# A change to a kernel

A Trainium2 kernel in raw Bass. Each change is traced through the code before it is run; then its result is given, and at the end why.

## The inputs

From the reference program:

~~~python
D_MODEL = 1024
BATCH = 1
SEQ = 2048
DEPTH = 1
DEC_BATCH = 1
DEC_SEQ = 32
PAST_LEN = 4096
CHUNK = 64
Q_BLOCK = 2 * CHUNK
HEAD_DIM = 64
D_R = D_MODEL // 2
D_F = D_MODEL - D_R
D_MIX = D_R + D_F
RWKV_HEADS = D_R // HEAD_DIM
FOX_HEADS = D_F // HEAD_DIM
DECAY_LORA = 64
A_LORA = 64
G_LORA = 128
RWKV_COLS = 3 * D_R + DECAY_LORA + A_LORA + G_LORA
FOX_COLS = 3 * D_F + FOX_HEADS + D_F
IN_COLS = RWKV_COLS + FOX_COLS
SHIFT = 2
N_EXPERTS = 32
N_GROUPS = 4
EXPERTS_PER_GROUP = N_EXPERTS // N_GROUPS
TOP_K = 2
D_EXPERT = D_MODEL // 2
MOE_BLOCK = 128
ALPHA = (2 * DEPTH) ** 0.25
BETA = (8 * DEPTH) ** -0.25
FORGET_BIAS = 3.0
LN_EPS = 1e-5
GN_EPS = 64e-5
QK_EPS = 1e-6
SCALE = HEAD_DIM ** -0.5
kernel_name = 'hybrid_rwkv7_fox_grouped_moe_stream_step'
~~~

The reference program's inputs, by name, type and shape:

~~~text
x_prompt: float32 [1, 2048, 1024]
x_sample: float32 [1, 32, 1024]
cache_fox_k: float32 [1, 1, 4096, 8, 64]
cache_fox_v: float32 [1, 1, 4096, 8, 64]
cache_fox_logf: float32 [1, 1, 4096, 8]
state_rwkv: float32 [1, 1, 8, 64, 64]
state_rwkv_shift: float32 [1, 1, 1, 1792]
w_in: float32 [1, 1024, 3848]
rwkv_mu: float32 [1, 1792]
rwkv_w0: float32 [1, 512]
rwkv_w2: float32 [1, 64, 512]
rwkv_a0: float32 [1, 512]
rwkv_a2: float32 [1, 64, 512]
rwkv_g2: float32 [1, 128, 512]
rwkv_k_k: float32 [1, 512]
rwkv_k_a: float32 [1, 512]
rwkv_r_k: float32 [1, 8, 64]
rwkv_lnx_w: float32 [1, 512]
rwkv_lnx_b: float32 [1, 512]
fox_b_f: float32 [1, 8]
fox_q_g: float32 [1, 64]
fox_k_g: float32 [1, 64]
w_out: float32 [1, 1024, 1024]
ln1_g: float32 [1, 1024]
ln1_b: float32 [1, 1024]
ln2_g: float32 [1, 1024]
ln2_b: float32 [1, 1024]
router_w: float32 [1024, 32]
router_b: float32 [32]
moe_w1: float32 [1, 32, 1024, 512]
moe_w3: float32 [1, 32, 1024, 512]
moe_w2: float32 [1, 32, 512, 1024]
~~~

## The kernel

This version passes the check below. Parts that the changes do not touch are left out, as marked.

~~~python
from contextlib import ExitStack
import concourse.bass as bass
from concourse import mybir
F32 = mybir.dt.float32
I32 = mybir.dt.int32
U32 = mybir.dt.uint32
ALU = mybir.AluOpType
ACT = mybir.ActivationFunctionType
AX_X = mybir.AxisListType.X
P = 128
D = 1024
KD = D // P
# ... lines 13 to 15 left out
NT = SEQ // P
TILES = NT + 1
ROWS = TILES * P
# ... lines 19 to 26 left out
EXPERTS = 32
# ... lines 28 to 52 left out
    def after(self, name, t):
        return self.sem, (t + self.ahead) * len(self.names) + self.names.index(name) + 1
def hold(eng, sem):
    eng.sem_inc(sem, 1)
def begin_stores(eng, stored, per_tile=16):
# ... lines 58 to 61 left out
        for slot in (0, 1):
            tile(2 * j + slot, slot, j)
    tile(NT, 0, NT // 2, **last)
def constants(nc, ctx):
# ... lines 66 to 71 left out
    ident, ones, upto, before, after = (sb(n, [P, P]) for n in ("ident", "ones", "upto", "before", "after"))
# ... lines 73 to 75 left out
    sb("expert", [P, TILES, 2])
    sb("logits", [P, TILES, EXPERTS])
    sb("gate", [P, TILES, 2])
    sb("rank", [P, TILES, 2])
    sb("counts", [P, EXPERTS])
    sb("row", [P, TILES, 2], I32)
# ... lines 82 to 95 left out
    with nc.Block() as block:
        @block.gpsimd
        def _(pool):
# ... lines 99 to 102 left out
            for out, back, op, col, row, base, fill in shapes:
                count = step(pool.memset(out[:, :], back))
                if op is not None:
# ... lines 106 to 120 left out
def fox_projection(nc, io, keep):
    with ExitStack() as ctx:
        def sb(name, shape, dt=F32):
            return ctx.enter_context(nc.sbuf_tensor(name, shape, dt))
        def sem(name):
            return ctx.enter_context(nc.semaphore(name))
        psum = [ctx.enter_context(nc.psum_tensor(f"fp{b}", [P, 512], F32)) for b in range(8)]
        X, Q, K, V, G, S, T = psum[0:2], psum[2], psum[3], psum[4], psum[5], psum[6], psum[7]
# ... lines 129 to 148 left out
        weights_loaded = sem("f_weights_loaded")
# ... lines 150 to 166 left out
        def _(sp):
# ... lines 168 to 170 left out
            with nc.allow_non_contiguous_dma(reason="small rows for all partitions"):
                sp.dma_start(bf[:, :], io["fox_b_f"].broadcast_to([P, HEADS])).then_inc(weights_loaded, 16)
                sp.dma_start(qg[:, :], io["fox_q_g"].broadcast_to([P, DH])).then_inc(weights_loaded, 16)
                sp.dma_start(kg[:, :], io["fox_k_g"].broadcast_to([P, DH])).then_inc(weights_loaded, 16)
# ... lines 175 to 300 left out
        def _(eng):
# ... lines 302 to 304 left out
            eng.wait_ge(weights_loaded, 48)
# ... lines 306 to 359 left out
C = 64
LEVELS = 6
def rwkv(nc, io, keep):
    semaphores = []
    with ExitStack() as ctx:
        def sb(name, shape, dt=F32):
            return ctx.enter_context(nc.sbuf_tensor(name, shape, dt))
# ... lines 367 to 408 left out
        weights_loaded = sem("r_weights_loaded")
# ... lines 410 to 473 left out
        def _(sp):
# ... lines 475 to 480 left out
            with nc.allow_non_contiguous_dma(reason="vectors of parameters, channels in rows"):
# ... lines 482 to 487 left out
                for dst, src in loads:
                    sp.dma_start(dst, src).then_inc(weights_loaded, 16)
# ... lines 490 to 578 left out
        def _(eng):
# ... lines 580 to 680 left out
            def prepare(u, slot, turn_no):
# ... lines 682 to 686 left out
                eng.wait_ge(weights_loaded, 16 * 11)
# ... lines 688 to 694 left out
            def turned_products(t, n):
# ... lines 696 to 701 left out
                lo = C // 2 if n == LEVELS else 0
                for e, c, p in CROSSED:
                    h = half_of(c)
                    mm = eng.matmul(CA[h, e, p * C + lo:(p + 1) * C], mab[h, e, p, :], XT[h, e, p, lo:C], start=True, stop=True)
                mm.then_inc(*pe.done(f"t{n}"))
            def products(t, n):
# ... lines 708 to 712 left out
                lo = C // 2 if n == LEVELS else 0
                for e, c, p in CROSSED:
                    h = half_of(c)
                    mm = eng.matmul(CB[h, e, p * C + lo:(p + 1) * C], X[h, e, p, :], t1[h, e, p, lo:C], start=True, stop=True)
# ... lines 717 to 867 left out
        def _(eng):
# ... lines 869 to 918 left out
            def prepare(u, s, j):
                project(u, "l")
                eng.wait_ge(weights_loaded, 16 * 11)
# ... lines 922 to 983 left out
        def _(eng):
# ... lines 985 to 994 left out
                eng.tensor_copy(earlier[h, 0, :], keep["before"][h, h])
                eng.tensor_copy(earlier[h, 1, :], keep["upto"][h, h])
                eng.tensor_copy(later[h, :], keep["after"][h, h])
            eng.memset(cum[:, :, 0:1], 0.0)
            eng.memset(st[:, :, :], 0.0)
            eng.wait_ge(weights_loaded, 16 * 11)
# ... lines 1001 to 1119 left out
            def merged(t, n):
                def each(m, lo):
                    return m.unsqueeze(1).unsqueeze(1).broadcast_to([P, 2, PAIRS, C - lo])
                lo = C // 2 if n == LEVELS else 0
                eng.wait_ge(*pe.after(f"u{n}", t))
                hold(eng, held)
                eng.copy_predicated(XT[:, :, :, lo:C], each(mask[:, 1, n - 1, lo:C], lo), eight(CB)[:, :, :, lo:C])\
# ... lines 1127 to 1236 left out
def fox_prompt(nc, io, keep):
    with ExitStack() as ctx:
        def sb(name, shape, dt=F32):
            return ctx.enter_context(nc.sbuf_tensor(name, shape, dt))
        def sem(name):
            return ctx.enter_context(nc.semaphore(name))
# ... lines 1243 to 1248 left out
        score = [[ctx.enter_context(nc.psum_tensor(f"a_score{c}{e}", [P, 512], F32)) for e in (0, 1)] for c in (0, 1)]
# ... lines 1250 to 1423 left out
        def _(eng):
            ident = keep["ident"][:, :]
            def scores(j, group):
                par = j % 2
                for t, c, m in group:
# ... lines 1429 to 1431 left out
                    for e in (0, 1):
# ... lines 1433 to 1435 left out
                        eng.matmul(score[n % 2][e][:, 0:m], pair_input(par, QUERY, t * P, P)[rows, :],
# ... lines 1437 to 1488 left out
        def _(eng):
            def exponent(j, t, e, h):
# ... lines 1491 to 1496 left out
                if prev is not None:
# ... lines 1498 to 1508 left out
        def _(eng):
            def reduce(j, group):
                par = j % 2
                for t, c, m in group:
# ... lines 1513 to 1517 left out
                    if c == 0:
                        eng.wait_ge((early_loaded if (t + 1) * P <= LATE else late_loaded)[par], 64 * (j // 2 + 1))
                        if prev is not None:
# ... lines 1521 to 1523 left out
                    for what, at, width in (("plain", 0, plain), ("diag", plain, P)):
                        if not width or (what == "diag" and not last):
                            continue
                        for e in (0, 1):
# ... lines 1528 to 1535 left out
                            eng.tensor_tensor_reduce(
                                out=cols(b, tt, e, a, width), in0=score[n % 2][e][:, at:at + width],
# ... lines 1538 to 1577 left out
def load_rows(sp, io, keep, t, slot, x_src, rows=P):
# ... lines 1579 to 1583 left out
def fox_sample(nc, io, keep):
# ... lines 1585 to 1591 left out
    with ExitStack() as ctx:
        def sb(name, shape, dt=F32):
            return ctx.enter_context(nc.sbuf_tensor(name, shape, dt))
        def sem(name):
            return ctx.enter_context(nc.semaphore(name))
        turned = [ctx.enter_context(nc.psum_tensor(f"c_turned{a}", [P, 512], F32)) for a in range(PAIRS)]
        score = [[ctx.enter_context(nc.psum_tensor(f"c_score{s}{g}", [P, 512], F32)) for g in (0, 1)] for s in (0, 1)]
# ... lines 1599 to 1615 left out
        pT, on = kT[:, 0, 0:3, :], kT[:, 1, 0, 0:P].rearrange("p (g d) -> p g d", g=2)
# ... lines 1617 to 1691 left out
        def _(eng):
# ... lines 1693 to 1704 left out
            def tails(b):
# ... lines 1706 to 1710 left out
                for g in (0, 1):
                    for n in range(BT):
                        eng.matmul(score[b % 2][g][:, n * P:(n + 1) * P], gates[:, b * BT + n, g, :], keep["after"][:, :],
                                   start=(n == 0), stop=False)
            def scores(b):
                if b == 0:
                    eng.wait_ge(queries_placed, 1)
                for a in range(PAIRS):
                    eng.wait_ge(*copied(b, a))
                    half = slice(a % 2 * DH, (a % 2 + 1) * DH)
                    mm = eng.matmul(score[b % 2][a // 2][half, :], qbd[:, a, :], kT[:, b % 2, a, :], start=False, stop=True)
                    if a % 2 == 1:
                        mm.then_inc(scored, 1)
            def new_scores():
                eng.wait_ge(reduced, 2 * (BATCHES - 1))
                eng.wait_ge(made, 6)
                for g in (0, 1):
                    out = score[BATCHES % 2][g]
# ... lines 1729 to 1735 left out
            for h in range(HEADS):
                mm = eng.matmul(score[1][0][0:CT, h:h + 1], lf[:, :, h], keep["ones"][:, 0:1], start=True, stop=True)
# ... lines 1738 to 1741 left out
            for g in (0, 1):
                mm = eng.matmul(score[1][1][:, g * CT:(g + 1) * CT],
# ... lines 1744 to 1767 left out
            def values(d):
                eng.wait_ge(p_copied, d + 1)
                for i, n in enumerate(p_copied_all[d]):
# ... lines 1771 to 1777 left out
                    for h in range(HEADS):
                        g, s = divmod(h, HG)
                        at = i * 256 + g * P + s * NEW
                        mm = eng.matmul(score[1][g][s * NEW:(s + 1) * NEW, 0:DH], pT[0:w, d % 3, at:at + NEW],
# ... lines 1782 to 1816 left out
        def _(eng):
# ... lines 1818 to 1825 left out
            eng.tensor_copy(tot[:, :, :].rearrange("n g (s i) -> n (g s) i", s=HG),
                            score[1][0][0:CT, 0:HEADS].unsqueeze(2).broadcast_to([CT, HEADS, NEW])).then_inc(tot_copied, 1)
# ... lines 1828 to 1835 left out
            eng.tensor_copy(cum[:, :, :], score[1][1][:, 0:2 * CT].rearrange("p (g n) -> p g n", g=2)).then_inc(cum_copied, 1)
            eng.wait_ge(cum_copied, 1)
            for b in range(BATCHES + 1):
                if b + 1 < BATCHES:
                    copies(b + 1)
                for g in (0, 1):
                    eng.wait_ge(scored, 2 * b + g + 1)
                    if b < BATCHES:
                        eng.tensor_tensor_reduce(
                            out=z[:, g, b * 512:(b + 1) * 512].rearrange("p (n t) -> p n t", n=BT),
                            in0=score[b % 2][g][:, :].rearrange("p (n t) -> p n t", n=BT),
                            in1=cum[:, g, b * BT:(b + 1) * BT].unsqueeze(2).broadcast_to([P, BT, P]), scale=-1.0, scalar=3.0e38,
                            op0=ALU.add, op1=ALU.min, accum_out=low[:, g, b:b + 1]).then_inc(reduced, 1)
                    else:
                        eng.tensor_tensor_reduce(
                            out=z[:, g, PAST:KEYS], in0=score[b % 2][g][:, 0:NEW], in1=zeros[:, :], scale=-1.0, scalar=3.0e38,
# ... lines 1852 to 1866 left out
            for g in (0, 1):
                eng.tensor_scalar(on[:, g, :], score[1][g][:, 0:DH], inv[:, g:g + 1], None, ALU.mult).then_inc(scaled, 1)
# ... lines 1869 to 1906 left out
    eng.indirect_dma_start(out=keep["e_x"][:, s, :], out_offset=None, in_=io["h"][:, :],
                           in_offset=bass.IndirectOffsetOnAxis(ap=index, axis=0),
                           bounds_check=ROWS - 1, oob_is_err=False).then_inc(keep["e_x_loaded"][s], 16)
def mix(nc, io, keep):
    with ExitStack() as ctx:
        def sb(name, shape, dt=F32):
            return ctx.enter_context(nc.sbuf_tensor(name, shape, dt))
        def sem(name):
            return ctx.enter_context(nc.semaphore(name))
        FT = ctx.enter_context(nc.psum_tensor("m_FT", [P, 512], F32))
        M = [[ctx.enter_context(nc.psum_tensor(f"m_M{s}{b}", [P, 512], F32)) for b in range(2)] for s in range(2)]
        HT = [ctx.enter_context(nc.psum_tensor(f"m_HT{b}", [P, 512], F32)) for b in range(2)]
        SC = ctx.enter_context(nc.psum_tensor("m_SC", [P, 512], F32))
        w = keep["shared"]
        rw = sb("m_rw", [P, KD, EXPERTS])
        gain, offset = sb("m_gain", [P, D]), sb("m_offset", [P, D])
# ... lines 1923 to 1929 left out
        ROUTED = [(0, 5), (5, 10), (10, 14), (14, NT), (NT, TILES)]
        LAST = len(ROUTED) - 1
        rb = sb("t_rb", [P, EXPERTS])
        score, sel, selm, gm, both, rank, base = (sb("t_" + n, [P, TILES, EXPERTS]) for n in (
            "score", "sel", "selm", "gm", "both", "rank", "base"))
        top = sb("t_top", [P, TILES, GROUPS, 8])
        gs, gbest, ebest = (sb("t_" + n, [P, TILES, 8]) for n in ("gs", "gbest", "ebest"))
        gidx, eidx = sb("t_gidx", [P, TILES, 8], U32), sb("t_eidx", [P, TILES, 8], U32)
        gid, gsum, ginv = (sb("t_" + n, [P, TILES]) for n in ("gid", "gsum", "ginv"))
        pick = sb("t_pick", [P, TILES, 2, EXPERTS])
        prod = sb("t_prod", [P, TILES, 2, EXPERTS])
        graw = sb("t_graw", [P, TILES, 2])
        COUNTS = [(SC, 2 * EXPERTS, 8 * EXPERTS)] * 3 + [(M[1][0], 0, 8 * EXPERTS), (M[1][1], 0, 8 * EXPERTS)]
        N2 = 2 * TILES
# ... lines 1944 to 1959 left out
        weights_loaded = sem("m_weights_loaded")
# ... lines 1961 to 1965 left out
        steps, chosen, based, picked, counted = (sem("t_" + n) for n in ("steps", "chosen", "based", "picked", "counted"))
        numbered, ends_known, blocks_turned = sem("d_numbered"), sem("d_ends_known"), sem("d_blocks_turned")
        blocks_known, marked, placed = sem("d_blocks_known"), sem("d_marked"), sem("d_placed")
        sums_copied, frames_summed, frames_known = sem("d_sums_copied"), sem("d_frames_summed"), sem("d_frames_known")
        fpe = Steps(sem("m_turned_pe_steps"), ["fT"])
        mpe = Steps(sem("m_product_pe_steps"), ["m"])
        mact = Steps(sem("m_product_act_steps"), ["fT"])
        mdve = Steps(sem("m_product_dve_steps"), ["f"])
        pe = Steps(sem("m_pe_steps"), ["hT0", "hT1", "score"])
        sact = Steps(sem("m_std_act_steps"), ["std"])
        act = Steps(sem("m_act_steps"), ["hT0", "hT1", "score"])
        dve = Steps(sem("m_dve_steps"), ["z0", "z1", "stats", "mv", "eps", "rstd", "norm", "gain", "out"])
        block = ctx.enter_context(nc.Block())
        @block.sync
        def _(sp):
            begin_stores(sp, stored)
            def store(t):
                sp.wait_ge(*dve.after("out", t))
                sp.dma_start(io["h"][t * P:(t + 1) * P, :], h[:, t % 2, :]).then_inc(stored[t % 2], 16)
            with nc.allow_non_contiguous_dma(reason="small rows for all partitions"):
                sp.dma_start(rw[:, :, :], io["router_w"].rearrange("(c p) n -> p c n", p=P)).then_inc(weights_loaded, 16)
                sp.dma_start(gain[:, :], io["ln1_g"].broadcast_to([P, D])).then_inc(weights_loaded, 16)
                sp.dma_start(offset[:, :], io["ln1_b"].broadcast_to([P, D])).then_inc(weights_loaded, 16)
                sp.dma_start(rb[:, :], io["router_b"].unsqueeze(0).broadcast_to([P, EXPERTS])).then_inc(bias_loaded, 16)
            for t in range(2, TILES):
                sp.wait_ge(*dve.after("z1", t - 2))
                if t < NT:
                    load_rows(sp, io, keep, t, t % 2, io["x_prompt"][0, t * P:(t + 1) * P, :])
                else:
                    sp.wait_ge(rows_padded, 1)
                    load_rows(sp, io, keep, t, t % 2, io["x_sample"][0], NEW)
                store(t - 2)
            store(NT - 1)
            store(NT)
            first_row, second_row = expert_loads(sp, io, keep)
            sp.wait_ge(blocks_known, 1)
            hold(sp, keep["e_sp_held"])
            first_row(0, 0, "w1")
            second_row(0, "w1")
            first_row(0, 0, "w3")
            second_row(0, "w3")
            sp.wait_ge(stored[0], 16 * (NT // 2 + 2))
            sp.wait_ge(stored[1], 16 * (NT // 2 + 1))
        @block.gpsimd
        def _(eng):
            eng.memset(keep["fy"][NEW:2 * NEW, NT, :], 0.0).then_inc(rest_zeroed, 1)
            eng.memset(keep["fy"][DH:P, NT, :], 0.0).then_inc(rest_zeroed, 1)
            eng.wait_ge(rest_zeroed, 2)
            eng.memset(gs[:, :, :], FAR).then_inc(padded, 1)
            eng.wait_ge(padded, 1)
            eng.iota(count_i[:, :], pattern=[[1, P]], base=0, channel_multiplier=0).then_inc(numbered, 1)
            eng.wait_ge(numbered, 1)
            eng.iota(frame_i[:, :], pattern=[[P, TILES], [0, 2]], base=0, channel_multiplier=1).then_inc(numbered, 1)
            eng.wait_ge(numbered, 2)
            eng.iota(col_i[:, :], pattern=[[-1, 2]], base=0, channel_multiplier=1).then_inc(numbered, 1)
            eng.wait_ge(numbered, 3)
            eng.tensor_copy(count[:, :], count_i[:, :]).then_inc(numbered, 1)
            eng.wait_ge(numbered, 4)
            eng.tensor_copy(frame[:, :], frame_i[:, :]).then_inc(numbered, 1)
            eng.wait_ge(numbered, 5)
            eng.tensor_copy(col[:, :], col_i[:, :]).then_inc(numbered, 1)
            eng.wait_ge(numbered, 6)
            eng.memset(frame[NEW:2 * NEW, 2 * NT:N2], 0.0).then_inc(numbered, 1)
            eng.wait_ge(numbered, 7)
            eng.memset(frame[DH:P, 2 * NT:N2], 0.0).then_inc(numbered, 1)
            eng.wait_ge(numbered, 8)
            eng.wait_ge(*dve.after("z1", NT - 2))
            eng.memset(x[0], 0.0).then_inc(rows_padded, 1)
            eng.wait_ge(stored[0], 16 * (NT // 2 + 2))
            eng.wait_ge(stored[1], 16 * (NT // 2 + 1))
            eng.wait_ge(frames_known, 1)
            for s in (0, 1):
                gather_frames(eng, io, keep, s, keep["frame_of"][:, s:s + 1])
        @block.tensor
        def _(eng):
            fpe.begin(eng)
            mpe.begin(eng)
            pe.begin(eng)
            ident = keep["ident"][:, :]
            def turn_f(t):
                eng.wait_ge(*mdve.after("f", t))
                eng.wait_ge(*mact.after("fT", t - 1))
# ... lines 2048 to 2054 stand in the diff
                for c in range(PAIRS):
# ... lines 2056 to 2061 stand in the diff
                        mm = eng.matmul(M[slot][half][:, :], fT[:, c, :],
                                        w[1][:, c, half * 512:(half + 1) * 512], start=False, stop=(c == PAIRS - 1))
                mm.then_inc(*mpe.done("m"))
            def turn_h(t):
                eng.wait_ge(*dve.after("out", t))
                for half in (0, 1):
                    eng.wait_ge(*act.after(f"hT{half}", t - 1))
                    for k in range(4):
                        c = 4 * half + k
                        mm = eng.transpose(HT[half][:, k * P:(k + 1) * P], h[:, t % 2, c * P:(c + 1) * P], ident)
                    mm.then_inc(*pe.done(f"hT{half}"))
            def scores(t):
# ... lines 2074 to 2080 stand in the diff
                mm.then_inc(*pe.done("score"))
            def ranks(n):
                lo, hi = ROUTED[n]
# ... lines 2084 to 2090 stand in the diff
                eng.matmul(bank[:, at_total:at_total + m], keep["ones"][0:rows, :], rhs, start=True, stop=True)
# ... lines 2092 to 2112 stand in the diff
            eng.matmul(info_row[0:1, 0:P], be[:, 0:1], ident, start=True, stop=True)
            eng.matmul(info_row[0:1, P:2 * P], fresh[:, :], ident, start=True, stop=True)
            eng.matmul(info_row[0:1, 2 * P:3 * P], fresh[:, :], keep["upto"][:, :], start=True, stop=True)\
               .then_inc(blocks_turned, 1)
            for n, (a, b) in enumerate(PIECES):
                eng.wait_ge(marked, n + 1)
                for m in range(a, b):
                    on = slice(m % 2 * HALF_ROWS, (m % 2 + 1) * HALF_ROWS)
                    mm = eng.matmul(frames[on, 0:HALF_BLOCKS], in_row[:, m, :], in_block[:, m, :],
                                    start=(m < 2), stop=(m >= N2 - 2))
            mm.then_inc(placed, 1)
            eng.wait_ge(sums_copied, 1)
            eng.matmul(frames_back[0:HALF_ROWS, 0:BLOCKS], stack[:, :], sums[:, 0:BLOCKS], start=True, stop=True)
            eng.matmul(frames_back[HALF_ROWS:P, 0:BLOCKS], stack[:, :], sums[:, BLOCKS:HALF_BLOCKS], start=True, stop=True)\
               .then_inc(frames_summed, 1)
        @block.scalar
        def _(eng):
            mact.begin(eng)
            sact.begin(eng)
            act.begin(eng)
            def copy_f(t):
                eng.wait_ge(*fpe.after("fT", t))
                eng.wait_ge(*mpe.after("m", t - 1))
                eng.copy(fT[:, :, :], FT[:, :].rearrange("p (a t) -> p a t", a=PAIRS)).then_inc(*mact.done("fT"))
            def deviation(t):
                eng.wait_ge(*dve.after("eps", t))
                eng.activation(std[:, :], mv[:, 2:3], ACT.Sqrt).then_inc(*sact.done("std"))
            def copy_h(t):
                for half in (0, 1):
                    eng.wait_ge(*pe.after(f"hT{half}", t))
                    eng.wait_ge(*pe.after("score", t - 1))
                    eng.copy(hT[:, 4 * half:4 * half + 4, :], HT[half][:, :].rearrange("p (a t) -> p a t", a=4))\
                       .then_inc(*act.done(f"hT{half}"))
            def copy_score(t):
                eng.wait_ge(*pe.after("score", t))
                eng.copy(keep["logits"][:, t, :], SC[:, 0:EXPERTS]).then_inc(*act.done("score"))
                for lo, hi in ROUTED:
                    if t == hi - 1:
                        eng.wait_ge(*act.after("score", t))
# ... lines 2152 to 2165 stand in the diff
            mdve.begin(eng)
            dve.begin(eng)
            eng.wait_ge(rest_zeroed, 2)
            count_of = [0]
            def at(ins):
                count_of[0] += 1
                ins.then_inc(steps, 1)
                eng.wait_ge(steps, count_of[0])
            def gate_f(t):
                eng.wait_ge(loaded[t % 2], 48 * (t // 2 + 1))
                eng.wait_ge(*fpe.after("fT", t - 1))
                eng.tensor_tensor(f[:, :].unsqueeze(1), keep["fy"][:, t:t + 1, :], og[t % 2].unsqueeze(1),
                                  ALU.mult).then_inc(*mdve.done("f"))
            def tile(t):
                slot = t % 2
                eng.wait_ge(*mpe.after("m", t))
                eng.wait_ge(*dve.after("out", t - 1))
                for half in (0, 1):
                    c = slice(half * 512, (half + 1) * 512)
                    eng.scalar_tensor_tensor(out=z[:, c], in0=x[slot][:, c], scalar=ALPHA, in1=M[slot][half][:, :],
                                             op0=ALU.mult, op1=ALU.add).then_inc(*dve.done(f"z{half}"))
                eng.wait_ge(*dve.after("z1", t))
                eng.wait_ge(stored[slot], 16 * (t // 2 + 1))
                eng.wait_ge(*pe.after("hT1", t - 1))
                normalise(eng, dve, held, sact.after("std", t), z[:, :], stats, mv, std[:, :], t)
                eng.wait_ge(*dve.after("norm", t))
                eng.tensor_tensor(z[:, :], z[:, :], gain[:, :], ALU.mult).then_inc(*dve.done("gain"))
                eng.wait_ge(*dve.after("gain", t))
                eng.tensor_tensor(h[:, slot, :], z[:, :], offset[:, :], ALU.add).then_inc(*dve.done("out"))
            def prepare():
                eng.wait_ge(bias_loaded, 16)
                eng.wait_ge(padded, 1)
                eng.wait_ge(numbered, 8)
                at(eng.tensor_tensor(stack[:, :], keep["ident"][:, 0:HALF_ROWS], keep["ident"][:, HALF_ROWS:P], ALU.add))
                at(eng.memset(clear[:, 0:1], 0.0))
                at(eng.tensor_tensor(clear[:, 1:2], keep["ident"][:, 0:1], keep["ident"][:, BLOCKS:BLOCKS + 1], ALU.add))
                at(eng.tensor_scalar(clear[:, 1:2], clear[:, 1:2], 2.0 * EXPERTS, None, ALU.mult))
                eng.memset(base[:, 0, :], 0.0).then_inc(based, 1)
            def choose(n):
                lo, hi = ROUTED[n]
                g, m = slice(lo, hi), hi - lo
                def over(ap, rest):
                    return ap.unsqueeze(2).broadcast_to([P, m, rest])
                def row(ap):
                    return ap.unsqueeze(1).broadcast_to([P, m, EXPERTS])
                def maxima(done, values, best, index):
                    for t in range(lo, hi):
                        eng.max(out=best[:, t, :], in_=values[:, t, :]).then_inc(chosen, 1)
                    eng.wait_ge(chosen, done + m)
                    for t in range(lo, hi):
                        eng.max_index(out=index[:, t, :], in_max=best[:, t, :], in_values=values[:, t, :])\
                           .then_inc(chosen, 1)
                    eng.wait_ge(chosen, done + 2 * m)
                eng.wait_ge(scored, n + 1)
                at(eng.tensor_tensor(sel[:, g, :], score[:, g, :], row(rb[:, :]), ALU.add))
                for t in range(lo, hi):
                    for k in range(GROUPS):
                        ins = eng.max(out=top[:, t, k, :], in_=sel[:, t, k * PER_GROUP:(k + 1) * PER_GROUP])
                    ins.then_inc(chosen, 1)
                eng.wait_ge(chosen, 5 * lo + m)
                at(eng.tensor_tensor(gs[:, g, 0:GROUPS].unsqueeze(3), top[:, g, :, 0:1], top[:, g, :, 1:2], ALU.add))
                maxima(5 * lo + m, gs, gbest, gidx)
                at(eng.tensor_copy(gid[:, g], gidx[:, g, 0:1].rearrange("p t o -> p (t o)")))
                at(eng.tensor_tensor(gm[:, g, :], row(keep["group_of"][:, :]), over(gid[:, g], EXPERTS), ALU.is_equal))
                at(eng.tensor_scalar(selm[:, g, :], gm[:, g, :], -FAR, FAR, ALU.mult, ALU.add))
                at(eng.tensor_tensor(gm[:, g, :], gm[:, g, :], sel[:, g, :], ALU.mult))
                at(eng.tensor_tensor(selm[:, g, :], selm[:, g, :], gm[:, g, :], ALU.add))
                maxima(5 * lo + 3 * m, selm, ebest, eidx)
                at(eng.tensor_copy(keep["expert"][:, g, :], eidx[:, g, 0:2]))
                for i in (0, 1):
                    at(eng.tensor_tensor(pick[:, g, i, :], row(keep["expert_id"][:, :]),
                                         keep["expert"][:, g, i:i + 1].broadcast_to([P, m, EXPERTS]), ALU.is_equal))
                eng.tensor_tensor(both[:, g, :], pick[:, g, 0, :], pick[:, g, 1, :], ALU.add).then_inc(picked, 1)
            def gates(lo, hi):
                g = slice(lo, hi)
                for i in (0, 1):
                    at(eng.tensor_tensor(prod[:, g, i, :], pick[:, g, i, :], score[:, g, :], ALU.mult))
                at(eng.tensor_reduce(graw[:, g, :], prod[:, g, :, :], AX_X, ALU.add))
                at(eng.tensor_tensor(gsum[:, g].unsqueeze(2), graw[:, g, 0:1], graw[:, g, 1:2], ALU.add))
                at(eng.reciprocal(ginv[:, g], gsum[:, g]))
                at(eng.tensor_tensor(keep["gate"][:, g, :], graw[:, g, :],
                                     ginv[:, g].unsqueeze(2).broadcast_to([P, hi - lo, 2]), ALU.mult))
            def bases(n):
                lo, hi = ROUTED[n]
# ... lines 2250 to 2256 stand in the diff
                    following = base[:, t + 1, :] if t < NT else keep["counts"][:, :]
                    eng.tensor_tensor(following, base[:, t, :], total, ALU.add).then_inc(based, 1)
                if n < LAST:
                    earlier(n)
            def earlier(n):
                lo, hi = ROUTED[n]
                bank, at_before, at_total = COUNTS[n]
                eng.wait_ge(based, hi + 1)
                eng.tensor_tensor(rank[:, lo:hi, :].rearrange("p t e -> p (t e)"),
                                  bank[:, at_before:at_before + (hi - lo) * EXPERTS],
                                  base[:, lo:hi, :].rearrange("p t e -> p (t e)"), ALU.add).then_inc(counted, 1)
            def places(lo, hi):
                g, c = slice(lo, hi), slice(2 * lo, 2 * hi)
                k = 2 * (hi - lo)
                for i in (0, 1):
                    at(eng.tensor_tensor(prod[:, g, i, :], pick[:, g, i, :], rank[:, g, :], ALU.mult))
                at(eng.tensor_reduce(keep["rank"][:, g, :], prod[:, g, :, :], AX_X, ALU.add))
                at(eng.tensor_copy(rank_i[:, c], keep["rank"][:, g, :].rearrange("p n i -> p (n i)")))
                at(eng.tensor_scalar(part_i[:, 0, c], rank_i[:, c], 6, None, ALU.arith_shift_right))
                at(eng.tensor_scalar(part_i[:, 1, c], rank_i[:, c], HALF_ROWS - 1, None, ALU.bitwise_and))
                at(eng.tensor_copy(part[:, :, c], part_i[:, :, c]))
                at(eng.tensor_tensor(in_row[:, c, :], count[:, 0:HALF_ROWS].unsqueeze(1).broadcast_to([P, k, HALF_ROWS]),
                                     part[:, 1, c].unsqueeze(2).broadcast_to([P, k, HALF_ROWS]), ALU.is_equal))
                at(eng.tensor_tensor(in_row[:, c, :], in_row[:, c, :],
                                     frame[:, c].unsqueeze(2).broadcast_to([P, k, HALF_ROWS]), ALU.mult))
            def behind(t):
# ... lines 2283 to 2305 stand in the diff
            choose(LAST)
            bases(LAST - 1)
            bases(LAST)
            eng.wait_ge(based, TILES + 1)
            at(eng.tensor_scalar(ci[:, :], keep["counts"][:, :], float(HALF_ROWS - 1), None, ALU.add))
            at(eng.tensor_scalar(ci[:, :], ci[:, :], 6, None, ALU.arith_shift_right))
            at(eng.tensor_copy(nb[:, :], ci[:, :]))
            at(eng.tensor_tensor_scan(out=end[:, :], data0=keep["ones"][:, 0:EXPERTS], data1=nb[:, :], initial=0.0,
                                      op0=ALU.mult, op1=ALU.add))
            at(eng.tensor_tensor(cmp[:, :, :], end[:, :].unsqueeze(1).broadcast_to([P, 2, EXPERTS]),
                                 col[:, :].unsqueeze(2).broadcast_to([P, 2, EXPERTS]), ALU.is_le))
            at(eng.tensor_reduce(be[:, :], cmp[:, :, :], AX_X, ALU.add))
            at(eng.scalar_tensor_tensor(out=be[:, :], in0=be[:, :], scalar=float(EXPERTS - 1), in1=clear[:, :],
                                        op0=ALU.min, op1=ALU.add))
            eng.tensor_tensor(fresh[:, :], be[:, 0:1], be[:, 1:2], ALU.not_equal).then_inc(ends_known, 1)
            at(eng.tensor_tensor(first[:, :], end[:, :], nb[:, :], ALU.subtract))
            at(eng.tensor_tensor(eq[:, :, :], pick[:, :, :, :].rearrange("p t i e -> p (t i) e"),
                                 first[:, :].unsqueeze(1).broadcast_to([P, N2, EXPERTS]), ALU.mult))
            eng.wait_ge(blocks_turned, 1)
            at(eng.tensor_copy(keep["block_info"][:, :, :],
                               info_row[0:1, 0:3 * P].rearrange("o (i b) -> o i b", i=3)[:, :, 0:HALF_BLOCKS]))
            eng.tensor_scalar(keep["block_info"][:, 2, :], keep["block_info"][:, 2, :], 1, None, ALU.bitwise_and)\
               .then_inc(blocks_known, 1)
            at(eng.tensor_reduce(half_block[:, :], eq[:, :, :], AX_X, ALU.add))
            eng.wait_ge(counted, LAST)
            earlier(LAST)
            eng.wait_ge(counted, LAST + 1)
            places(ROUTED[LAST - 1][0], TILES)
            at(eng.tensor_tensor(half_block[:, :], half_block[:, :], part[:, 0, :], ALU.add))
            for a, b in PIECES:
                eng.tensor_tensor(in_block[:, a:b, :], count[:, 0:HALF_BLOCKS].unsqueeze(1).broadcast_to([P, b - a, HALF_BLOCKS]),
                                  half_block[:, a:b].unsqueeze(2).broadcast_to([P, b - a, HALF_BLOCKS]), ALU.is_equal)\
                   .then_inc(marked, 1)
            eng.wait_ge(placed, 1)
            eng.tensor_copy(sums[:, :], frames[:, 0:HALF_BLOCKS]).then_inc(sums_copied, 1)
            eng.wait_ge(frames_summed, 1)
            eng.tensor_copy(keep["frame_of"][:, :], frames_back[:, 0:BLOCKS]).then_inc(frames_known, 1)
            at(eng.tensor_scalar(second[:, :], half_block[:, :], float(BLOCKS), None, ALU.is_ge))
            at(eng.scalar_tensor_tensor(out=half_block[:, :], in0=half_block[:, :], scalar=float(P), in1=part[:, 1, :],
                                        op0=ALU.mult, op1=ALU.add))
            at(eng.scalar_tensor_tensor(out=keep["row"][:, :, :].rearrange("p n i -> p (n i)"), in0=second[:, :],
                                        scalar=float(HALF_ROWS - BLOCKS * P), in1=half_block[:, :],
                                        op0=ALU.mult, op1=ALU.add))
            gates(ROUTED[LAST - 1][0], TILES)
def experts(nc, io, keep):
    with ExitStack() as ctx:
        def sb(name, shape, dt=F32):
            return ctx.enter_context(nc.sbuf_tensor(name, shape, dt))
        def sem(name):
            return ctx.enter_context(nc.semaphore(name))
        KE = DE // P
        XT = [ctx.enter_context(nc.psum_tensor(f"e_XT{b}", [P, 512], F32)) for b in range(2)]
        H1 = ctx.enter_context(nc.psum_tensor("e_H1", [P, 512], F32))
        H3 = ctx.enter_context(nc.psum_tensor("e_H3", [P, 512], F32))
        GT = ctx.enter_context(nc.psum_tensor("e_GT", [P, 512], F32))
        Y = [ctx.enter_context(nc.psum_tensor(f"e_Y{b}", [P, 512], F32)) for b in range(2)]
        w2 = sb("e_w2", [P, 3, KE, D])
        first_of, second_of = keep["e_first"], keep["e_second"]
        first_of["w2"], second_of["w2"] = w2[:, 0:2, :, :], w2[:, 2, :, :]
        upper, lower = slice(0, HALF_ROWS), slice(HALF_ROWS, P)
        idx = sb("e_idx", [P, 2], I32)
        x = keep["e_x"]
        xT = sb("e_xT", [P, 2, KD, P])
        a = sb("e_a", [P, DE])
        g = sb("e_g", [P, DE])
        gT = sb("e_gT", [P, KE, P])
        y = sb("e_y", [P, 2, D])
        first_loaded, second_loaded = keep["e_first_loaded"], keep["e_second_loaded"]
        pool = Steps(sem("e_pool_steps"), ["idx"])
        x_loaded = keep["e_x_loaded"]
        stored = [sem(f"e_stored{s}") for s in (0, 1)]
        held, sp_held = sem("e_pool_held"), keep["e_sp_held"]
        xpe = Steps(sem("e_x_pe_steps"), ["xT0", "xT1"], ahead=2)
        xact = Steps(sem("e_x_act_steps"), ["xT0"])
        xdve = Steps(sem("e_x_dve_steps"), ["xT1"])
        pe = Steps(sem("e_pe_steps"), ["h1", "h3"])
        act = Steps(sem("e_act_steps"), ["a"])
        dve = Steps(sem("e_dve_steps"), ["g"])
        ype = Steps(sem("e_y_pe_steps"), ["gT", "y0", "y1"])
        yact = Steps(sem("e_y_act_steps"), ["y0"])
# ... lines 2386 to 2438 left out
        def _(eng):
# ... lines 2440 to 2455 left out
            def product(name, b, s, j, place):
                w, out = {"h1": "w1", "h3": "w3"}[name], {"h1": H1, "h3": H3}[name]
                for k in range(KD):
                    on, off = k == 0, k == KD - 1
                    eng.matmul(out[lower, :], xT[:, s, k, lower], second_of[w][:, k, :], start=on, stop=off)
                    mm = eng.matmul(out[upper, :], xT[:, s, k, upper], first_of[w][:, bass.ds(place, 1), k, :], start=on, stop=off)
                mm.then_inc(*pe.done(name))
# ... lines 2463 to 2479 left out
            def body(b, s, j, first=False, following=True):
# ... lines 2481 to 2485 left out
                product("h1", b, s, j, place)
# ... lines 2487 to 2490 left out
                product("h3", b, s, j, place)
# ... lines 2492 to 2561 left out
def combine(nc, io, keep):
    with ExitStack() as ctx:
        def sb(name, shape, dt=F32):
            return ctx.enter_context(nc.sbuf_tensor(name, shape, dt))
        def sem(name):
            return ctx.enter_context(nc.semaphore(name))
# ... lines 2568 to 2576 left out
        weights_loaded = sem("z_weights_loaded")
# ... lines 2578 to 2592 left out
        def _(sp):
# ... lines 2594 to 2606 left out
            sp.dma_start(gain[:, :], io["ln2_g"].broadcast_to([P, D])).then_inc(weights_loaded, 16)
            sp.dma_start(offset[:, :], io["ln2_b"].broadcast_to([P, D])).then_inc(weights_loaded, 16)
            load(2)
            load(3)
            for t in range(TILES):
                if t + SLOTS < TILES:
                    load(t + SLOTS)
                store(t)
            for s in range(SLOTS):
                sp.wait_ge(stored[s], 16 * len(range(s, TILES, SLOTS)))
        @block.gpsimd
        def _(eng):
# ... lines 2619 to 2630 left out
            eng.wait_ge(weights_loaded, 32)
            for t in range(TILES):
                s, _ = turn(t)
                if t + SLOTS < TILES:
# ... lines 2635 to 2638 left out
        def _(eng):
            pe.begin(eng)
            eng.wait_ge(scaled_made, 1)
            for t in range(TILES):
# ... lines 2643 to 2656 left out
        def _(eng):
# ... lines 2658 to 2675 left out
            for t in range(TILES):
                s, _ = turn(t)
                if t + 2 < TILES:
# ... lines 2679 to 2683 left out
        def _(eng):
# ... lines 2685 to 2687 left out
            eng.wait_ge(weights_loaded, 32)
# ... lines 2689 to 2696 left out
            for t in range(TILES):
# ... lines 2698 to 2711 left out
def build(nc, io):
    with ExitStack() as ctx:
        keep = constants(nc, ctx)
        io["xT"] = nc.dram_tensor("scratch_xT", (TILES, P, D), F32, kind="Internal").ap()
# ... lines 2716 to 2720 left out
        with ExitStack() as inner:
# ... lines 2722 to 2727 left out
            keep["fy"] = inner.enter_context(nc.sbuf_tensor("fy", [P, TILES, DG], F32))
# ... lines 2729 to 2734 left out
            keep["e_first"] = {"w1": keep["fy"][:, 0:NT, :].rearrange("p (s k) n -> p s k n", s=2),
                               "w3": inner.enter_context(nc.sbuf_tensor("e_w3", [P, 2, KD, DE], F32))[:, :, :, :]}
# ... lines 2737 to 2779 left out
~~~

## The check

Each version is built for the chip and then run in the instruction-level simulator with its race detector on. The run must end, and the outputs must be finite and agree with the reference within bounds. A version can fail by a data race, a semaphore race, a deadlock, NaN or inf, wrong values, a read of memory that it has not written, or a refusal by the build. The simulator fills memory that was never written with NaN and refuses most reads of bytes that still belong to an earlier tile. The race detector takes semaphore waits and drains, with what follows from them, as order. Queue order serves between TensorE's matmuls and transposes, except in the row-tile case below; on another engine it does not order a compute instruction's write after an earlier compute instruction's read, whatever the distance. It also counts as data races, when nothing orders them, two engines on one PSUM bank and 32-partition quadrant, reads included; two matmuls from different row tiles of one tiling mode into one bank and quadrant; and two Pool instructions in which different Q7 cores both read or both write the same 16 partitions, the cores being counted from each operand's start partition. A wait on an engine's compute instruction covers its earlier compute instructions. Most reads of SBUF or PSUM bytes last written under another tensor's name are refused, padding included.

## Change 1, to the kernel above

~~~diff
--- before.py
+++ after.py
@@ -2048,7 +2048,7 @@
                 for a in range(PAIRS):
                     mm = eng.transpose(FT[:, a * P:(a + 1) * P], f[:, a * P:(a + 1) * P], ident)
                 mm.then_inc(*fpe.done("fT"))
-            def product(t):
+            def product_of_ry(t):
                 slot = t % 2
                 if t >= 2:
                     eng.wait_ge(*dve.after("z1", t - 2))
@@ -2056,6 +2056,8 @@
                     for half in (0, 1):
                         eng.matmul(M[slot][half][:, :], ry[slot][:, c, :], w[0][:, c, half * 512:(half + 1) * 512],
                                    start=(c == 0), stop=False)
+            def product_of_f(t):
+                slot = t % 2
                 eng.wait_ge(*mact.after("fT", t))
                 for c in range(PAIRS):
                     for half in (0, 1):
@@ -2074,7 +2076,7 @@
                 eng.wait_ge(*act.after("hT1", t))
                 eng.wait_ge(*act.after("score", t - 1))
                 for n, (lo, hi) in enumerate(ROUTED):
-                    if COUNTS[n][0] is SC and t == min(hi + 2, NT):
+                    if COUNTS[n][0] is SC and t == hi + 1:
                         eng.wait_ge(counted, n + 1)
                 for c in range(KD):
                     mm = eng.matmul(SC[:, 0:EXPERTS], hT[:, c, :], rw[:, c, :], start=(c == 0), stop=(c == KD - 1))
@@ -2084,7 +2086,7 @@
                 bank, at_before, at_total = COUNTS[n]
                 eng.wait_ge(picked, n + 1)
                 if bank is SC:
-                    eng.wait_ge(*act.after("score", hi + 1))
+                    eng.wait_ge(*act.after("score", hi))
                 m = (hi - lo) * EXPERTS
                 rows = NEW if lo == NT else P
                 rhs = both[0:rows, lo:hi, :].rearrange("p t e -> p (t e)")
@@ -2092,21 +2094,22 @@
                 eng.matmul(bank[:, at_before:at_before + m], keep["before"][0:rows, :], rhs, start=True, stop=True)\
                    .then_inc(ranked, 1)
             eng.wait_ge(keep["w_out_loaded"], 32)
-            turn_f(0)
-            product(0)
+            for t in (0, 1):
+                turn_f(t)
+                product_of_ry(t)
+                product_of_f(t)
             eng.wait_ge(weights_loaded, 48)
-            turn_f(1)
-            product(1)
             for t in range(TILES):
                 turn_h(t)
                 if t + 2 < TILES:
                     turn_f(t + 2)
+                    product_of_ry(t + 2)
                 scores(t)
                 for n, (lo, hi) in enumerate(ROUTED):
-                    if COUNTS[n][0] is SC and t == hi + 1:
+                    if COUNTS[n][0] is SC and t == hi:
                         ranks(n)
                 if t + 2 < TILES:
-                    product(t + 2)
+                    product_of_f(t + 2)
             ranks(LAST - 1)
             ranks(LAST)
             eng.wait_ge(ends_known, 1)
@@ -2152,14 +2155,13 @@
                         eng.activation(score[:, lo:hi, :], keep["logits"][:, lo:hi, :], ACT.Sigmoid).then_inc(scored, 1)
             copy_f(0)
             copy_f(1)
+            deviation(0)
             for t in range(TILES):
-                if t < NT:
-                    deviation(t)
                 copy_h(t)
                 if t + 2 < TILES:
                     copy_f(t + 2)
-                if t == NT - 1:
-                    deviation(NT)
+                if t + 1 < TILES:
+                    deviation(t + 1)
                 copy_score(t)
         @block.vector
         def _(eng):
@@ -2250,7 +2252,7 @@
                 bank, at_before, at_total = COUNTS[n]
                 eng.wait_ge(ranked, n + 1)
                 if bank is SC:
-                    eng.wait_ge(*act.after("score", min(hi + 1, NT)))
+                    eng.wait_ge(*act.after("score", hi))
                 for t in range(lo, hi):
                     eng.wait_ge(based, t + 1)
                     total = bank[:, at_total + (t - lo) * EXPERTS:at_total + (t - lo + 1) * EXPERTS]
@@ -2283,23 +2285,23 @@
                 if t == 0:
                     prepare()
                 for n, (lo, hi) in enumerate(ROUTED[:LAST - 1]):
-                    if t == hi + 2 and t < NT:
-                        eng.wait_ge(counted, n)
+                    if t == hi + 1:
                         bases(n)
-                        eng.wait_ge(counted, n + 1)
-                        places(lo, hi)
+                        if n < LAST - 2:
+                            eng.wait_ge(counted, n + 1)
+                            places(lo, hi)
                     if t == hi:
                         choose(n)
                         gates(lo, hi)
             gate_f(0)
             gate_f(1)
+            eng.wait_ge(weights_loaded, 48)
             for t in range(TILES):
                 tile(t)
                 if t + 2 < TILES:
                     gate_f(t + 2)
                 if t < NT:
                     behind(t)
-            bases(LAST - 2)
             choose(LAST - 1)
             eng.wait_ge(counted, LAST - 1)
             places(*ROUTED[LAST - 2])
~~~

### Trace

1. The diff in order.
- `product` splits into `product_of_ry` (M[slot], `ry`, `w[0]`, wait on z1) and `product_of_f` (wait on fT, `w[1]`, increments `m`).
- `scores` waits for `counted` at t == hi + 1 (was min(hi + 2, NT)).
- `ranks` waits for score hi (was hi + 1).
- PE preamble: tiles 0 and 1 in full, then `weights_loaded`. In the loop, ry(t+2) comes before the scores, `ranks(n)` at t == hi, f(t+2) last.
- ACT: `deviation(0)` first, then `deviation(t+1)` before `copy_score(t)`.
- `bases` waits for score hi.
- DVE `behind`: `bases(n)` at hi + 1, `places` there only for n < 2. A new `weights_loaded` wait is added, and the late `bases(LAST - 2)` goes.

2. Constants. SEQ 2048 gives NT = 16, TILES = 17. ROUTED is (0,5), (5,10), (10,14), (14,16), (16,17) and LAST = 4. SC serves n = 0, 1, 2. The SC ranks are issued at t = 5, 10, 14 and their bases run in behind(6), behind(11), behind(15). All three satisfy `if t < NT`, so bases(2) runs exactly once, in the loop, and the removed late call is replaced.

3. Does ry(t+2) read loaded rows? `ry` has no wait of its own. It follows `turn_f(t+2)`, which waits on `mdve.after("f", t+2)`. That increment follows `eng.wait_ge(loaded[t % 2], 48 * (t // 2 + 1))`: 96 on slot 0 for tile 2, 432 for tile 16. Preamble tiles follow their `turn_f` likewise. SP reloads slot t%2 only after z1(t-2), itself after m(t-2). Closed.

4. Is M[slot] free when ry(t+2) starts? `eng.wait_ge(*dve.after("z1", t - 2))` with argument t+2 waits for z1(t), the last DVE read of that slot's two banks. Between ry and f the PE writes only SC, by the scores and ranks 0 to 2, so no `start=True` lands in the open banks and the written-bits survive. HT and FT get their transposes earlier in the iteration. f(t+2) adds with `start=False`. Ranks 3 and 4 use M[1] after the loop: picked 4 follows tile(16), so z1(15) is past.

5. fT and FT. `copy_f(t+2)` waits for m(t+1). f(t+1) is issued at PE iteration t-1 (or in the preamble). `turn_f(t+2)` waits for fT(t+1). In the preamble `copy_f(1)` waits for m(0), which needs only fT(0). No circle.

6. Who covers gain and offset in tile(0)? Earlier, the chain was the PE wait, turn_f(1), copy_f(1), deviation(0), norm. Now turn_f(1) comes before the PE wait, so that chain is gone. The DVE's own `eng.wait_ge(weights_loaded, 48)` stands before the tile loop and 48 is the sum of all three DMAs, so a partial count cannot pass. `rw` is first read in scores(0), after the PE's wait. `rb` has `bias_loaded`. Closed.

7. Can deviation(t+1) before copy_score(t) lock? Start, t = 0: ACT does copy_h(0), copy_f(2), then waits for eps(1). DVE does tile(0), gate_f(2), behind(0) with `prepare`, tile(1). `prepare` needs bias, padded and numbered 8, none waiting on ACT. tile(1) needs m(1) (preamble), out(0), and hT1(0), already issued. So eps(1) comes. scores(1) then waits for act score 0, which follows.

8. Trip t = 5. PE: turn_h(5), turn_f(7), ry(7) after z1(5), scores(5), then ranks(0), needing picked 1 and act score 5.
- picked 1: choose(0) in behind(5) needs scored 1, from ACT iteration 4 after deviation(5). That needs eps(5), from tile(5), which precedes behind(5).
- score 5: ACT needs deviation(6), so eps(6), from tile(6) after behind(5). tile(6) needs m(6), issued at PE iteration 4, and hT1(5), issued before ranks(0).
Neither asks for f(7), which stands behind ranks(0). The suspected circle is open.

9. Trip t = 6. scores(6) waits for counted 1. DVE runs tile(6), gate_f(8) (needs fT(7), issued at PE iteration 5), then bases(0): ranked 1 and act score 5 both available. `based` is 1 from prepare and goes to 6 over five tiles; `earlier(0)` waits for 6 and makes counted 1. None needs score 6. Meanwhile ACT's copy_f(8) needs turn_f(8), which stands before scores(6) and needs gate_f(8), before behind(6). Closed.

10. Last trips. At 14, ranks(2) waits for picked 3, from choose(2) in behind(14), fed by scored 3 of ACT iteration 13. Score 14 follows deviation(15), fed by tile(15) with m(15) from PE iteration 13. f(16) follows ranks(2). behind(15) makes `based` 15 and counted 3, freeing scores(15). Score 15 comes after deviation(16), from tile(16); m(16) is issued already. choose(3) stands after tile(16), so scored 4 is reachable. ACT issues deviations 0, then 1 to 16: seventeen, one per tile.

11. SC sharing. Scores use columns 0:32, ranks 64:224 and 256:416 at most. Can ACT or PE meet the DVE reads in bank SC? ranks(n) waits for act score hi, so copy_score(hi) is finished. bases also waits for act score hi and for ranked. The next PE write to SC is scores(hi+1), held by counted n+1, whose increment is on the last DVE read in `earlier(n)`. copy_score(hi+1) needs that scores(hi+1). So PE, DVE, PE, ACT are in strict order. The start flag of scores(hi+1) clears bits only, and rank data has been read by then.

12. Does the removed `wait_ge(counted, n)` guard anything? places(0) waits for counted 1 before bases(1), and places(1) for counted 2 before bases(2). Only DVE increments `counted`. For n = 2, `eng.wait_ge(counted, LAST - 1)` is 3 and precedes `places(*ROUTED[LAST - 2])`, covering the rank read. bases(3) makes counted 4, matching `eng.wait_ge(counted, LAST)`. `prod` is shared by gates and places, each step waited through `at`.

13. std and mv. deviation(t+1) waits for eps(t+1), which follows tile t's DVE use of std. DVE waits for std(t) before going on to the next mv. The body of `normalise` is left out, but its arguments are unchanged. The banks behind `info_row` and `frames` are not printed; their writes follow ends_known, which follows scored 5 and all the in-loop DVE reads of SC.

14. Weighing. No operand shape, allocation or engine choice changed, so the build has nothing new to refuse. The riskiest access is the earlier use of SC by ranks(n) at t = hi and the DVE reads one tile later. It closes at both ends by `eng.wait_ge(*act.after("score", hi))` and `if COUNTS[n][0] is SC and t == hi + 1: eng.wait_ge(counted, n + 1)`. The lost cover for gain is replaced by the new DVE wait, and the traced circles do not close. The forecast is a pass.

Verdict before the run: it passes the check (chance of passing: 93 in 100).

### Result

The version passed the check. It also gave the right result on a Trainium2 chip.

## Why change 1 passed

A near version failed with a data race:

~~~text
RaceCondition: Single-core race (core 0)
READ(m_gain) without proper synchronization with prior op WRITE(m_gain) that updates m_weights_loaded to 32, but this READ only waited on m_weights_loaded >= 0. The prior op is SDMA packets on HWDGE queue of SP (qSPDynamicHW) engines 0,1,2,3,4,5,6,7,8,9,10,11,12,13,14,15 (#286 on engine 0).
Prior Instruction I-23744 :  SP DMACopy out=[dt.float32@m_gain_set:[[1024, 128], [1, 1024]]] in=[dt.float32@in_ln1_g_set:[[0, 128], [1, 1024]]] queue=qSPDynamicHW mode=Copy oob_is_err=True cce_op=AluOpType.bypass single_packet=False ant_dge_precooked=True  update:S[m_weights_loaded]+=16
[cut]
~~~

From that version to this one:

~~~diff
--- before.py
+++ after.py
@@ -2296,4 +2296,5 @@
             gate_f(0)
             gate_f(1)
+            eng.wait_ge(weights_loaded, 48)
             for t in range(TILES):
                 tile(t)
~~~

`gain` and `offset` are the weak point. The SP queue loads them with DMAs on `m_weights_loaded`, and DVE first reads them in tile(0). The code before the change had no DVE wait on that semaphore. PE waited for 48 before `turn_f(1)`, `copy_f(1)` followed that, and ACT issued `deviation(0)` after `copy_f(1)`. DVE's wait for std(0) therefore carried the weights' order.

The change puts `turn_f(1)` ahead of the PE wait and breaks this chain. The new DVE line `eng.wait_ge(weights_loaded, 48)` before `tile(t)` replaces it. Three DMAs of 16 make 48, so rw, gain and offset have all landed.

The near version differs by that line alone. Its message names `READ(m_gain)` against `WRITE(m_gain)`, with the read waiting on `m_weights_loaded >= 0`. The write is I-23744, the SP copy from `in_ln1_g_set`. The reading instruction is cut off; it is likely the multiply `eng.tensor_tensor(z[:, :], z[:, :], gain[:, :], ALU.mult)`. The rule comes from the message and agrees with the Trainium skill's page on DMA: only the full completion count shows that data has landed.

The earlier use of SC also holds: ranks and bases wait for score hi, and scores(hi + 1) waits for counted n + 1.

The trace in hindsight. The forecast was right. Step 6 decided it: it found the lost chain through turn_f(1), copy_f(1) and deviation(0), and the DVE wait that replaces it. The near run confirms that this wait is needed.

Step 5 holds: the wait `eng.wait_ge(keep["w_out_loaded"], 32)` stands before `turn_f(0)`, so fT(0) already includes it, and it adds no circle. The recounted semaphore values, trips 5, 6, 14 and 15, and SC columns 64:224 and 256:416 hold.

Step 13 rested on left-out lines, the body of `normalise` and the banks of `info_row` and `frames`. The pass settles those doubts for the simulator, along with the deadlock questions of steps 7 to 10.

To carry over. When a wait on a DMA semaphore moves later on one engine's queue, list the other engines that read the loaded buffers and relied on it through a chain of semaphores. Check that each still has a path to the full count before its first read.
